# A change to a kernel

A Trainium2 kernel in Tile. Each change is traced through the code before it is run; then its result is given, and at the end why.

## The inputs

From the reference program:

~~~python
D_MODEL = 1024
BATCH = 1
SEQ = 512
DEPTH = 2
HEAD_DIM = 64
CONV_CH = 256
CONV_K = 31
SC_CH = 256
SC_K = 3
SWA_Q_HEADS = 4
SWA_KV_HEADS = 2
WINDOW = 128
BLOCK = 128
FOX_HEADS = 4
N_BUCKETS = 32
MAX_DISTANCE = 128
D_FF = 2816
N_BRANCH = 4
EPS = 1e-6
NEG_INF = -1e30
SWA_COLS = (SWA_Q_HEADS + 2 * SWA_KV_HEADS) * HEAD_DIM
FOX_COLS = 3 * FOX_HEADS * HEAD_DIM + FOX_HEADS
_SIZES = (CONV_CH, CONV_CH,
          SC_CH, SC_CH, SC_CH,
          SWA_Q_HEADS * HEAD_DIM, SWA_KV_HEADS * HEAD_DIM, SWA_KV_HEADS * HEAD_DIM,
          FOX_HEADS * HEAD_DIM, FOX_HEADS * HEAD_DIM, FOX_HEADS * HEAD_DIM, FOX_HEADS,
          N_BRANCH * D_MODEL)
SPLITS = tuple(int(s) for s in np.cumsum(_SIZES)[:-1])
IN_COLS = int(sum(_SIZES))
kernel_name = "hybrid_gated_conformer_shortconv_swa_fox"
_drawn_inputs = setup_inputs
def setup_inputs(seed: int = 0) -> dict:
    key = jax.random.key(seed)
    ks = jax.random.split(key, 32)
    L, D = DEPTH, D_MODEL
    return {
        "x": _normal(ks[0], (BATCH, SEQ, D), 1.0),
        "rel_bias": _normal(ks[1], (N_BUCKETS, SWA_Q_HEADS), 0.5),
        "ffn1_norm": 1.0 + _normal(ks[2], (L, D), 0.05),
        "ffn1_w_gate": _normal(ks[3], (L, D, D_FF), D ** -0.5),
        "ffn1_w_up": _normal(ks[4], (L, D, D_FF), D ** -0.5),
        "ffn1_w_down": _normal(ks[5], (L, D_FF, D), D_FF ** -0.5),
        "mix_norm": 1.0 + _normal(ks[6], (L, D), 0.05),
        "w_in": _normal(ks[7], (L, D, IN_COLS), D ** -0.5),
        "b_forget": 3.0 + _normal(ks[8], (L, FOX_HEADS), 0.5),
        "conf_dw": _normal(ks[9], (L, CONV_K, CONV_CH), CONV_K ** -0.5),
        "conf_dw_b": _normal(ks[10], (L, CONV_CH), 0.02),
        "conf_ln_g": 1.0 + _normal(ks[11], (L, CONV_CH), 0.05),
        "conf_ln_b": _normal(ks[12], (L, CONV_CH), 0.02),
        "conf_w_out": _normal(ks[13], (L, CONV_CH, D), CONV_CH ** -0.5),
        "sc_conv": _normal(ks[14], (L, SC_K, SC_CH), SC_K ** -0.5),
        "sc_w_out": _normal(ks[15], (L, SC_CH, D), SC_CH ** -0.5),
        "swa_q_norm": 1.0 + _normal(ks[16], (L, HEAD_DIM), 0.05),
        "swa_k_norm": 1.0 + _normal(ks[17], (L, HEAD_DIM), 0.05),
        "swa_sink": _normal(ks[18], (L, SWA_Q_HEADS), 0.5),
        "swa_w_o": _normal(ks[19], (L, SWA_Q_HEADS * HEAD_DIM, D), (SWA_Q_HEADS * HEAD_DIM) ** -0.5),
        "fox_q_norm": 1.0 + _normal(ks[20], (L, HEAD_DIM), 0.05),
        "fox_k_norm": 1.0 + _normal(ks[21], (L, HEAD_DIM), 0.05),
        "fox_w_o": _normal(ks[22], (L, FOX_HEADS * HEAD_DIM, D), (FOX_HEADS * HEAD_DIM) ** -0.5),
        "w_out": _normal(ks[23], (L, D, D), D ** -0.5),
        "ffn2_norm": 1.0 + _normal(ks[24], (L, D), 0.05),
        "ffn2_w_gate": _normal(ks[25], (L, D, D_FF), D ** -0.5),
        "ffn2_w_up": _normal(ks[26], (L, D, D_FF), D ** -0.5),
        "ffn2_w_down": _normal(ks[27], (L, D_FF, D), D_FF ** -0.5),
    }
def setup_inputs(seed=0):
    import zlib
    import numpy as np
    out = dict(_drawn_inputs(seed))
    spreads = {}
    factors = {'conf_dw_b': 3.4,
     'conf_ln_b': 7.088,
     'swa_q_norm': 8.0,
     'swa_k_norm': 8.0,
     'swa_sink': 29.626,
     'fox_q_norm': 6.609,
     'fox_k_norm': 5.872}
    for name, (base, spread) in spreads.items():
        noise = np.random.default_rng([zlib.crc32(name.encode()), seed]).standard_normal(out[name].shape)
        drawn = base * np.exp(spread * noise) if base else spread * noise
        out[name] = __import__('jax').numpy.asarray(drawn.astype(out[name].dtype))
    for name, factor in factors.items():
        out[name] = (out[name] * factor).astype(out[name].dtype)
    return out
~~~

## The kernel

This version passes the check below.

~~~python
from collections import deque
from contextlib import ExitStack
import numpy as np
import concourse.bass as bass
from concourse import mybir
F32 = mybir.dt.float32
F32R = mybir.dt.float32r
BF16 = mybir.dt.bfloat16
I32 = mybir.dt.int32
AF = mybir.ActivationFunctionType
ALU = mybir.AluOpType
AX = mybir.AxisListType
P = 128
S = 512
NB = 4
D = 1024
KD = 8
FF = 2816
NF = 22
HALVES = ((0, 12), (12, 22))
EPS = 1e-6
NEG = -1e30
O_N1, O_NM, O_N2 = 0, 8, 16
O_DW = 24
O_DWB = O_DW + 62
O_LNG = O_DWB + 2
O_LNB = O_LNG + 2
O_SC = O_LNB + 2
O_AQ = O_SC + 6
O_AK, O_FQ, O_FK = O_AQ + 1, O_AQ + 2, O_AQ + 3
O_SK = O_AK + 3
O_BF = O_SK + 4
NPAR = O_BF + 4
C_ONE = 0
C_ID = 128
C_TRI = 256
C_CM = 768
C_M = 896
C_1 = 902
C_HALF = 903
C_OH = 905
C_NEG = C_OH + 384
NCST = C_NEG + 384
SWA_PAIRS = ((0, 2), (1, 3))
NMM = 4
ZORDER = ("ca0", "cb0", "ca1", "cb1", "aq0", "sc0", "aq1", "sx0", "ak", "sb0", "V",
          "sc1", "fq0", "sx1", "fq1", "sb1", "fk0", "fk1")
def _trunk(tc, xin, wst, wv, par, relb, cst, out):
    nc = tc.nc
    ctx = ExitStack()
    sb = ctx.enter_context(tc.tile_pool(name="sb", bufs=1))
    psp = ctx.enter_context(tc.tile_pool(name="ps", bufs=1, space=bass.MemoryType.PSUM))
    uid = [0]
    def T(shape, dt, tag, bufs=1):
        uid[0] += 1
        return sb.tile(shape, dt, tag=tag, bufs=bufs, name=f"{tag}_{uid[0]}")
    def PSM():
        uid[0] += 1
        return psp.tile([P, S], F32, tag="mm", bufs=NMM, name=f"mm_{uid[0]}")
    def PSB():
        uid[0] += 1
        return psp.tile([P, S], F32, tag="bg", bufs=8 - NMM, name=f"bg_{uid[0]}")
    def TP():
        return T([P, S], F32, "tp", 4)
    def SP():
        return T([P, S], F32, "sp", 3)
    def SM(n):
        return T([P, n], F32, f"sm{n}", 6)
    def LT(i, dt=F32R):
        return T([P, S], dt, f"L{i}")
    def f(ap):
        return ap.bitcast(F32)
    active, waiting, small = [], deque(), deque()
    def step(g):
        try:
            next(g)
            return True
        except StopIteration:
            return False
    def spawn(g):
        if step(g):
            active.append(g)
    def tick(start=0, nsmall=0):
        active[:] = [g for g in list(active) if step(g)]
        for _ in range(start):
            if waiting:
                spawn(waiting.popleft())
        for _ in range(nsmall):
            if small:
                small.popleft()()
    V, A = nc.vector, nc.scalar
    mm = nc.tensor.matmul
    def stt(o, i0, s, i1, a, b):
        V.scalar_tensor_tensor(out=o, in0=i0, scalar=s, in1=i1, op0=a, op1=b)
    def ts(o, i0, s1, s2, a, b=None):
        if b is None:
            V.tensor_scalar(out=o, in0=i0, scalar1=s1, scalar2=None, op0=a)
        else:
            V.tensor_scalar(out=o, in0=i0, scalar1=s1, scalar2=s2, op0=a, op1=b)
    x = [T([P, S], F32, f"x{k}") for k in range(KD)]
    pt_ = T([P, 2 * NPAR], F32, "par")
    ct = T([P, C_OH], F32, "cst")
    nc.sync.dma_start(pt_, par)
    ones = ct[:, C_ONE:C_ONE + P]
    one = ct[:, C_1:C_1 + 1]
    half = ct[:, C_HALF:C_HALF + 2]
    ident = ct[:, C_ID:C_ID + P]
    tri = ct[:, C_TRI:C_TRI + S]
    def cm(i):
        return ct[:, C_M + i:C_M + i + 1]
    def pc(l, o, n=1):
        return pt_[:, l * NPAR + o:l * NPAR + o + n]
    nchunk = wst.shape[0]
    sched = []
    ci = 0
    per_ffn = 2 * NF + 2 * (NF // 2)
    n_mix_head = ZORDER.index("V")
    n_mix_tail = len(ZORDER) - 1 - n_mix_head + 4 * (2 + 8) + 8
    for l in range(2):
        n1 = per_ffn + n_mix_head
        for _ in range(n1):
            sched.append(("w", ci))
            ci += 1
        for kc in range(4):
            sched.append(("v", l * 4 + kc))
        for _ in range(n_mix_tail + per_ffn):
            sched.append(("w", ci))
            ci += 1
    assert ci == nchunk
    loaded = deque()
    pos = [0]
    AHEAD = 2
    def load_one():
        kind, i = sched[pos[0]]
        pos[0] += 1
        n = 1024 if kind == "w" else 776
        src = wst[i] if kind == "w" else wv[i]
        st = T([P, n], F32, "ws", 2)
        wh = T([P, n], F32R, "wh", 3)
        wl = T([P, n], F32R, "wl", 3)
        nc.sync.dma_start(st, src)
        split(wh, wl, st)
        loaded.append((wh, wl))
    def load_first():
        ts_ = []
        for i in range(2):
            pos[0] += 1
            ts_.append((T([P, 1024], F32, "ws", 2), T([P, 1024], F32R, "wh", 3), T([P, 1024], F32R, "wl", 3)))
        nc.sync.dma_start(x[0], xin[:, 0, :])
        for h in range(2):
            sl = slice(512 * h, 512 * h + 512)
            for i in range(2):
                nc.sync.dma_start(ts_[i][0][:, sl], wst[i, :, sl])
            for k in (1, 2, 3) if h == 0 else (4, 5, 6, 7):
                nc.sync.dma_start(x[k], xin[:, k, :])
        nc.sync.dma_start(ct, cst[:, 0:C_OH])
        norm_split(st, 0)
        for h in range(2):
            sl = slice(512 * h, 512 * h + 512)
            for t in ts_:
                split(t[1][:, sl], t[2][:, sl], t[0][:, sl])
            for k in (1, 2, 3) if h == 0 else (4, 5, 6, 7):
                norm_split(st, k)
        loaded.extend(t[1:] for t in ts_)
        spawn(norm_end(st))
    def nextw():
        while len(loaded) <= AHEAD and pos[0] < len(sched):
            load_one()
        return loaded.popleft()
    def kt(w, c=P):
        return [t.rearrange("p (k c) -> p k c", c=c) for t in w]
    def mm3(ps, w, xx, first, last):
        mm(ps, lhsT=w[0], rhs=xx[0], start=first, stop=False)
        mm(ps, lhsT=w[0], rhs=xx[1], start=False, stop=False)
        mm(ps, lhsT=w[1], rhs=xx[0], start=False, stop=last)
    def split(o_hi, o_lo, src):
        A.copy(o_hi, src)
        V.tensor_sub(o_lo, src, f(o_hi))
    def rsq(v, n):
        r, t = SM(n), SM(n)
        ri = r.bitcast(I32)
        ts(ri, v.bitcast(I32), 1, None, ALU.logical_shift_right)
        ts(ri, ri, -1, 0x5F3759DF, ALU.mult, ALU.add)
        for _ in range(3):
            stt(t, r, -0.5, r, ALU.mult, ALU.mult)
            V.tensor_mul(t, t, v)
            stt(r, t, 1.5, r, ALU.add, ALU.mult)
        return r
    def row_factor(src, scale, eps, res):
        ps = PSB()
        for j in range(NB):
            mm(ps[:, j:j + 1], lhsT=src[:, j * P:(j + 1) * P], rhs=one, start=True, stop=True)
        v = SM(NB)
        ts(v, ps[:, 0:NB], scale, eps, ALU.mult, ALU.add)
        r = rsq(v, NB)
        yield
        ps = PSB()
        for j in range(NB):
            nc.tensor.transpose(ps[:, j * P:(j + 1) * P], r[:, j:j + 1].to_broadcast([P, P]), ident)
        A.copy(res, ps)
    class Norm:
        pass
    def norm_begin(l, off):
        st = Norm()
        st.l, st.off, st.x = l, off, []
        st.ss = None
        return st
    def norm_split(st, k):
        g = pc(st.l, st.off + k)
        hi = T([P, S], F32R, f"xh{k}")
        lo = T([P, S], F32R, f"xl{k}")
        A.activation(hi, x[k], AF.Identity, scale=g)
        stt(lo, x[k], g, f(hi), ALU.mult, ALU.subtract)
        st.x.append((hi, lo))
        norm_sq(st, k)
    def norm_sq(st, k):
        if st.ss is None:
            st.ss = LT(24, F32)
            A.activation(st.ss, x[k], AF.Square)
        else:
            sq = TP()
            A.activation(sq, x[k], AF.Square)
            V.tensor_add(st.ss, st.ss, sq)
    def norm_end(st):
        st.rb = LT(28, F32)
        yield
        yield from row_factor(st.ss, 1.0 / D, EPS, st.rb)
    def renorm(st):
        st.x = []
        for k in range(KD):
            y = TP()
            hi = T([P, S], F32R, f"xh{k}")
            lo = T([P, S], F32R, f"xl{k}")
            stt(y, x[k], pc(st.l, st.off + k), st.rb, ALU.mult, ALU.mult)
            split(hi, lo, y)
            st.x.append((hi, lo))
    def proj(st, w, ps):
        for k in range(KD):
            mm3(ps, (w[0][:, k, :], w[1][:, k, :]), st.x[k], k == 0, k == KD - 1)
    def proj2(st, wa, pa, wb, pb):
        for k in range(KD):
            for w, ps in ((wa, pa), (wb, pb)):
                mm3(ps, (w[0][:, k, :], w[1][:, k, :]), st.x[k], k == 0, k == KD - 1)
            if k in (4, 6):
                tick()
    def down(hs, mg, nk, after):
        pss = [PSM() for _ in range(4)]
        for kc in range(nk):
            w = kt(nextw(), S)
            for c in range(4):
                for kk in range(2):
                    mm3(pss[c], (w[0][:, kk, c * P:(c + 1) * P], w[1][:, kk, c * P:(c + 1) * P]),
                        hs[2 * kc + kk], kc == 0 and kk == 0, kc == nk - 1 and kk == 1)
                if kc == nk - 1:
                    after(4 * mg + c, pss[c])
    def ffn(st, nxt, fin=None, first=False):
        for hi_, (t0, t1) in enumerate(HALVES):
            hs = []
            def hidden(t, pg, pu, rb):
                sg, us = TP(), TP()
                V.tensor_mul(sg, pg, rb)
                A.activation(sg, sg, AF.Silu)
                V.tensor_mul(us, pu, rb)
                V.tensor_mul(us, us, sg)
                i = 2 * (t - t0)
                h, hl = LT(i), LT(i + 1)
                split(h, hl, us)
                hs.append((h, hl))
            for t in range(t0, t1):
                wg, wu = kt(nextw()), kt(nextw())
                pg, pu = PSM(), PSM()
                if t < 1:
                    proj2(st, wg, pg, wu, pu)
                else:
                    proj(st, wg, pg)
                    proj(st, wu, pu)
                if first and t == 0:
                    spawn(setup())
                hidden(t, pg, pu, st.rb)
                tick()
            last = hi_ == 1
            def after(d, ps):
                if last and fin is not None and d == KD - 1:
                    for c in (slice(0, 256), slice(256, S)):
                        stt(x[d][:, c], ps[:, c], 0.5, x[d][:, c], ALU.mult, ALU.add)
                        fin(d, c)
                    return
                stt(x[d], ps, 0.5, x[d], ALU.mult, ALU.add)
                if last and nxt is not None:
                    norm_split(nxt, d)
                if last and fin is not None:
                    fin(d, slice(0, S))
            for mg in range(2):
                down(hs, mg, (t1 - t0) // 2, after)
            if last and nxt is not None:
                spawn(norm_end(nxt))
    idb = T([P, P], BF16, "idb")
    cmb = T([P, P], BF16, "cmb")
    bias = T([P, 4, 256], F32, "bias")
    def setup():
        V.tensor_copy(idb, ident)
        V.tensor_copy(cmb, ct[:, C_CM:C_CM + P])
        rt = T([32, 4], F32, "rt")
        nc.gpsimd.dma_start(rt, relb)
        oh = TP()
        nc.gpsimd.dma_start(oh[0:32, 0:384], cst[0:32, C_OH:C_OH + 384])
        ng = TP()
        nc.gpsimd.dma_start(ng[0:4, 0:384], cst[0:4, C_NEG:C_NEG + 384])
        yield
        yield
        ps = PSB()
        mm(ps[0:4, 0:384], lhsT=rt, rhs=oh[0:32, 0:384], start=True, stop=True)
        br = TP()
        V.tensor_add(br[0:4, 0:384], ps[0:4, 0:384], ng[0:4, 0:384])
        scr = tc.dram_tile([4, P * 385], F32, name="toep")
        dst = bass.AP(tensor=scr.tensor, offset=scr.offset, ap=[[P * 385, 4], [385, P], [1, 384]])
        nc.gpsimd.dma_start(dst, br[0:4, 0:384].rearrange("p (o c) -> p o c", o=1).to_broadcast([4, P, 384]))
        src = bass.AP(tensor=scr.tensor, offset=scr.offset + 127, ap=[[384, P], [P * 385, 4], [1, 256]])
        nc.gpsimd.dma_start(bias, src)
    def mixer(l, st, nxt):
        cacc = [None, None]
        uu = [None, None]
        def conv_tap(c, j):
            def go():
                w, src = pc(l, O_DW + c * 31 + j), uu[c][:, j:j + S]
                if j == 0:
                    cacc[c] = T([P, S], F32, f"cacc{c}")
                    A.activation(cacc[c], src, AF.Identity, bias=pc(l, O_DWB + c), scale=w)
                else:
                    stt(cacc[c], src, w, cacc[c], ALU.mult, ALU.add)
            return go
        def glu(c, pa, pb):
            sg, ca = TP(), TP()
            V.tensor_mul(ca, pa, st.rb)
            if c == 0:
                V.tensor_mul(sg, pb, st.rb)
                A.activation(sg, sg, AF.Sigmoid)
            else:
                A.activation(sg, pb, AF.Sigmoid)
            u = T([P, 30 + S], F32, f"u{c}")
            uu[c] = u
            V.memset(u[:, 0:30], 0.0)
            V.tensor_mul(u[:, 30:30 + S], ca, sg)
            small.extend(conv_tap(c, j) for j in range(31))
            if c == 1:
                small.append(lambda: spawn(layernorm()))
        confT = []
        def layernorm():
            q0, q1, r = SP(), SP(), SP()
            V.tensor_add(q0, cacc[0], cacc[1])
            yield
            ps = PSB()
            mm(ps, lhsT=ones, rhs=q0, start=True, stop=True)
            for c in range(2):
                stt(cacc[c], ps, -4.0, cacc[c], ALU.mult, ALU.add)
            A.activation(q0, cacc[0], AF.Square)
            A.activation(q1, cacc[1], AF.Square)
            V.tensor_add(q0, q0, q1)
            yield
            yield from row_factor(q0, 1.0 / 256, EPS, r)
            for c in range(2):
                y, sg = TP(), TP()
                V.tensor_mul(y, cacc[c], r)
                ts(y, y, pc(l, O_LNG + c), pc(l, O_LNB + c), ALU.mult, ALU.add)
                A.activation(sg, y, AF.Sigmoid)
                V.tensor_mul(y, y, sg)
                hi, lo = LT(20 + 2 * c), LT(21 + 2 * c)
                split(hi, lo, y)
                confT.append((hi, lo))
                yield
        def qk_norm(ps, isq, zs, v, i, n, done):
            sq = TP()
            A.copy(zs[i], ps)
            A.activation(sq, ps, AF.Square)
            yield
            pb = PSB()
            for j in range(NB):
                mm(pb[:, 2 * j:2 * j + 2], lhsT=sq[:, j * P:(j + 1) * P], rhs=half, start=True, stop=True)
            c = 1.0 if isq else 1.0 / 64
            ts(v[:, 8 * i:8 * i + 8], pb[:, 0:8], c, 64 * c * EPS, ALU.mult, ALU.add)
            if i == n - 1:
                r = rsq(v, 8 * n)
                for k in range(n):
                    rr = SP()
                    A.copy(rr.rearrange("p (h c) -> p h c", c=64),
                           r[:, 8 * k:8 * k + 8].rearrange("p (h o) -> p h o", o=1).to_broadcast([P, 8, 64]))
                    yield
                    ps = PSB()
                    for j in range(NB):
                        nc.tensor.transpose(ps[:, j * P:(j + 1) * P], rr[:, j * P:(j + 1) * P], ident)
                    done(k, zs[k], ps)
        def qk_apply(z, off, ps, res):
            t = TP()
            stt(t, z, pc(l, off), ps, ALU.mult, ALU.mult)
            split(res[0], res[1], t)
            return res
        bq, bk = T([P, S], F32R, "bq"), T([P, S], F32R, "bk")
        def forget():
            z = fl.rearrange("p j h -> p (j h)")
            ab, e, w, t = SM(16), SM(16), SM(16), SM(16)
            ts(ab, z, -1.0, None, ALU.mult)
            V.tensor_tensor(out=ab, in0=ab, in1=z, op=ALU.min)
            A.activation(e, ab, AF.Exp)
            ts(w, e, 1.0, None, ALU.add)
            A.activation(t, w, AF.Ln)
            stt(e, w, -1.0, e, ALU.add, ALU.subtract)
            V.reciprocal(w, w)
            V.tensor_mul(e, e, w)
            V.tensor_sub(t, t, e)
            stt(t, z, 0.0, t, ALU.min, ALU.subtract)
            lg = T([P, NB, 4, 32], F32, "L25")
            V.memset(lg, 0.0)
            t3 = t.rearrange("p (j h o) -> p j h o", j=NB, o=1)
            for c in range(4):
                ts(lg[:, :, :, c:c + 1], t3, 1.0 if c < 2 else -1.0, None, ALU.mult)
            yield
            yield
            ps = PSB()
            for j in range(NB):
                mm(ps[:, j * P:], lhsT=lg[:, j].rearrange("p h c -> p (h c)"), rhs=tri[:, 0:S - j * P],
                   start=j == 0, stop=j == NB - 1)
            hi, lo = LT(24), TP()
            A.copy(hi, ps)
            V.tensor_sub(lo, ps, f(hi))
            for o, m in ((bq, 0), (bk, 3)):
                t = TP()
                ts(t, lo, cm(m + 1), cm(m + 2), ALU.mult, ALU.add)
                stt(o, f(hi), cm(m), t, ALU.mult, ALU.add)
        fo = [(None, None), (None, None)]
        ptile = {}
        def fox_unit(h, i):
                t, r = h // 2, slice(64 * (h % 2), 64 * (h % 2) + 64)
                W = (i + 1) * P
                N = max(W, 256)
                qs_, hb = slice(i * P, (i + 1) * P), slice(32 * h, 32 * h + 4)
                ps = PSB()
                (qh, ql), (kh, kl) = fq[t], fk[t]
                mm(ps[:, 0:N], lhsT=qh[r, qs_], rhs=kh[r, 0:N], start=True, stop=False)
                mm(ps[:, qs_], lhsT=idb, rhs=cmb, start=False, stop=False)
                mm(ps[:, 0:N], lhsT=qh[r, qs_], rhs=kl[r, 0:N], start=False, stop=False)
                mm(ps[:, 0:N], lhsT=ql[r, qs_], rhs=kh[r, 0:N], start=False, stop=False)
                mm(ps[:, 0:N], lhsT=bq[hb, qs_], rhs=bk[hb, 0:N], start=False, stop=True,
                   tile_position=(32 * h, 0))
                nm, sm = SM(1), SM(1)
                V.tensor_reduce(nm, ps[:, 0:W], AX.X, ALU.max, negate=True)
                p = SP()
                A.activation(p[:, 0:W], ps[:, 0:W], AF.Exp, bias=nm, accum_out=sm)
                V.reciprocal(sm, sm)
                A.activation(p[:, 0:W], p[:, 0:W], AF.Identity, scale=sm)
                yield
                if i == 0:
                    ptile["h"] = T([P, 2048], F32R, "pth").rearrange("p (q j c) -> p q j c", q=4, j=4)
                    ptile["l"] = T([P, 2048], F32R, "ptl").rearrange("p (q j c) -> p q j c", q=4, j=4)
                    V.memset(f(ptile["h"][:, 2, 3, :]), 0.0)
                    V.memset(f(ptile["l"][:, 2, 3, :]), 0.0)
                pT = PSB()
                for j in range(i + 1):
                    nc.tensor.transpose(pT[:, j * P:(j + 1) * P], p[:, j * P:(j + 1) * P], ident)
                split(ptile["h"][:, i, 0:i + 1, :].rearrange("p j c -> p (j c)"),
                      ptile["l"][:, i, 0:i + 1, :].rearrange("p j c -> p (j c)"), pT[:, 0:W])
        def fox_out(h):
                yield
                t, r = h // 2, slice(64 * (h % 2), 64 * (h % 2) + 64)
                if h % 2 == 0:
                    fo[t] = (LT(16 + 2 * t), LT(17 + 2 * t))
                ps = PSB()
                for j in range(NB):
                    q0 = min(j, 2)
                    v0, v1 = (z[:, j, P + t * P:P + (t + 1) * P] for z in (vh, vl))
                    p0, p1 = ptile["h"][:, q0:, j, :], ptile["l"][:, q0:, j, :]
                    o = ps[:, q0 * P:]
                    mm(o, lhsT=v0, rhs=p0, start=j == 0, stop=False)
                    mm(o, lhsT=v0, rhs=p1, start=False, stop=False)
                    mm(o, lhsT=v1, rhs=p0, start=False, stop=j == NB - 1)
                split(fo[t][0][r, :], fo[t][1][r, :], ps[r, :])
        aq, ak = [], [None]
        so = [(None, None), (None, None)]
        stile = {}
        nsk = SM(4)
        ts(nsk, pc(l, O_SK, 4), -1.0, None, ALU.mult)
        def swa_unit(pr, n):
                W = P if n == 0 else 256
                nb = W // P
                qs_ = slice(n * P, (n + 1) * P)
                c0 = max(n - 1, 0) * P
                (qh, ql), (kh, kl) = aq[pr], ak[0]
                s = SP().rearrange("p (h k) -> p h k", h=2)
                for hf in range(2):
                    r = slice(64 * hf, 64 * hf + 64)
                    ps = PSB()
                    mm3(ps[:, 0:256], (qh[r, qs_], ql[r, qs_]), (kh[r, c0:c0 + 256], kl[r, c0:c0 + 256]),
                        True, True)
                    V.tensor_add(s[:, hf, 0:W], ps[:, 0:W], bias[:, 2 * pr + hf, 256 - W:256])
                mx, es, sm = SM(2), SM(2), SM(2)
                V.tensor_reduce(mx, s[:, :, 0:W], AX.X, ALU.max, negate=True)
                V.tensor_tensor(out=mx, in0=mx, in1=nsk[:, 2 * pr:2 * pr + 2], op=ALU.min)
                for hf in range(2):
                    h1 = slice(hf, hf + 1)
                    A.activation(es[:, h1], pc(l, O_SK + 2 * pr + hf), AF.Exp, bias=mx[:, h1])
                    A.activation(s[:, hf, 0:W], s[:, hf, 0:W], AF.Exp, bias=mx[:, h1], accum_out=sm[:, h1])
                V.tensor_add(sm, sm, es)
                V.reciprocal(sm, sm)
                for hf in range(2):
                    A.activation(s[:, hf, 0:W], s[:, hf, 0:W], AF.Identity, scale=sm[:, hf:hf + 1])
                yield
                yield
                if n == 0:
                    stile["h"] = T([P, 2048], F32R, "pth").rearrange("p (h s c) -> p h s c", h=2, s=8)
                    stile["l"] = T([P, 2048], F32R, "ptl").rearrange("p (h s c) -> p h s c", h=2, s=8)
                    V.memset(f(stile["h"][:, :, 6, :]), 0.0)
                    V.memset(f(stile["l"][:, :, 6, :]), 0.0)
                pT = PSB()
                for hf in range(2):
                    for b in range(nb):
                        nc.tensor.transpose(pT[:, hf * W + b * P:hf * W + (b + 1) * P],
                                            s[:, hf, b * P:(b + 1) * P], ident)
                sl = (slice(0, 1), slice(1, 3), slice(3, 5), slice(5, 8, 2))[n]
                split(stile["h"][:, :, sl, :], stile["l"][:, :, sl, :],
                      pT[:, 0:2 * W].rearrange("p (h b c) -> p h b c", h=2, b=nb))
        def swa_out(pr):
                yield
                yield
                so[pr] = (LT(26 + 2 * pr), LT(27 + 2 * pr))
                for hf in range(2):
                    r = slice(64 * hf, 64 * hf + 64)
                    ps = PSB()
                    for n_, j in enumerate((0, 2, 1, 3)):
                        q0 = min(j, 2) * P
                        v0, v1 = vh[:, j, 0:P], vl[:, j, 0:P]
                        p0 = stile["h"][:, hf, 2 * j:2 * j + 2, :]
                        p1 = stile["l"][:, hf, 2 * j:2 * j + 2, :]
                        o = ps[:, q0:q0 + 256]
                        mm(o, lhsT=v0, rhs=p0, start=n_ == 0, stop=False, skip_group_check=True)
                        mm(o, lhsT=v0, rhs=p1, start=False, stop=False, skip_group_check=True)
                        mm(o, lhsT=v1, rhs=p0, start=False, stop=n_ >= 2, skip_group_check=True)
                    split(so[pr][0][r, :], so[pr][1][r, :], ps[r, :])
        QK_A, QK_F = ("aq0", "aq1", "ak"), ("fq0", "fq1", "fk0", "fk1")
        zp = {}
        fq, fk = [None] * 2, [None] * 2
        scT = []
        vh, vl = T([P, NB, 384], F32R, "vh"), T([P, NB, 384], F32R, "vl")
        fl = T([P, NB, 4], F32, "fl")
        va, vf = T([P, 24], F32, "va"), T([P, 32], F32, "vf")
        def values():
            pv = [PSM() for _ in range(NB)]
            for kc in range(4):
                w = kt(nextw(), 388)
                for j in range(NB):
                    sl = slice(j * P, (j + 1) * P)
                    for kk in range(2):
                        xh, xl = st.x[2 * kc + kk]
                        mm3(pv[j][:, 0:388], (xh[:, sl], xl[:, sl]), (w[0][:, kk, :], w[1][:, kk, :]),
                            kc == 0 and kk == 0, kc == 3 and kk == 1)
                tick(1, 2)
            for j in range(NB):
                split(vh[:, j, :], vl[:, j, :], pv[j][:, 0:384])
                V.tensor_add(fl[:, j, :], pv[j][:, 384:388], pc(l, O_BF, 4))
            spawn(forget())
        za, zf = [], []
        def done_a(k, z, ps):
            res = qk_apply(z, O_AK if k == 2 else O_AQ, ps, (LT(16 + 2 * k), LT(17 + 2 * k)))
            if k < 2:
                aq.append(res)
                return
            ak[0] = res
            for pr in range(2):
                waiting.extend(swa_unit(pr, n) for n in range(NB))
                waiting.append(swa_out(pr))
        def done_f(k, z, ps):
            res = qk_apply(z, O_FQ if k < 2 else O_FK, ps, (LT(8 + 2 * k), LT(9 + 2 * k)))
            (fq, fk)[k // 2][k % 2] = res
            if k == 3:
                for h in range(4):
                    waiting.extend(fox_unit(h, i) for i in range(NB))
                    waiting.append(fox_out(h))
        def evacuate(z, ps):
            c = int(z[-1]) if z[-1].isdigit() else 0
            if z in ("ca0", "ca1"):
                zp[z] = ps
            elif z in ("cb0", "cb1"):
                glu(c, zp[f"ca{c}"], ps)
            elif z in QK_A:
                i = QK_A.index(z)
                za.append(LT(i, F32))
                spawn(qk_norm(ps, i < 2, za, va, i, 3, done_a))
            elif z in QK_F:
                i = QK_F.index(z)
                zf.append(LT(3 + i, F32))
                spawn(qk_norm(ps, i < 2, zf, vf, i, 4, done_f))
            elif z in ("sc0", "sc1"):
                su = T([P, 2 + S], F32, "su")
                zp["su"] = su
                V.memset(su[:, 0:2], 0.0)
                A.copy(su[:, 2:2 + S], ps)
            elif z in ("sx0", "sx1"):
                su = zp["su"]
                V.tensor_mul(su[:, 2:2 + S], su[:, 2:2 + S], ps)
            else:
                su, t = zp["su"], TP()
                A.activation(t, su[:, 0:S], AF.Identity, scale=pc(l, O_SC + 3 * c))
                for j in (1, 2):
                    stt(t, su[:, j:j + S], pc(l, O_SC + 3 * c + j), t, ALU.mult, ALU.add)
                V.tensor_mul(t, t, ps)
                hi, lo = LT(22 + 2 * c), LT(23 + 2 * c)
                split(hi, lo, t)
                scT.append((hi, lo))
        wa, wb = kt(nextw()), kt(nextw())
        pa, pb_ = PSM(), PSM()
        proj2(st, wa, pa, wb, pb_)
        evacuate("ca0", pa)
        evacuate("cb0", pb_)
        for z in ZORDER[2:]:
            if z == "V":
                values()
                continue
            w, ps = kt(nextw()), PSM()
            proj(st, w, ps)
            if z == "ca1":
                renorm(st)
            evacuate(z, ps)
            tick(1, 2)
        mg_ = [None] * KD
        mT = []
        mslots = (8, 10, 12, 14, 16, 18, 26, 28)
        def branch(ops, kind, rates):
            for mg in range(2):
                wo = kt(nextw(), S)
                for c in range(4):
                    d = 4 * mg + c
                    w, pg, pp = kt(nextw()), PSM(), PSM()
                    proj(st, w, pg)
                    for kk in range(2):
                        mm3(pp, (wo[0][:, kk, c * P:(c + 1) * P], wo[1][:, kk, c * P:(c + 1) * P]),
                            ops[kk], kk == 0, kk == 1)
                    sg = TP()
                    A.activation(sg, pg, AF.Tanh, scale=0.5)
                    if kind == 0:
                        mg_[d] = LT(d, F32)
                        stt(mg_[d], sg, 1.0, pp, ALU.add, ALU.mult)
                    else:
                        stt(sg, sg, 1.0, pp, ALU.add, ALU.mult)
                        V.tensor_add(mg_[d], mg_[d], sg)
                    if kind == 3:
                        hi, lo = LT(mslots[d]), LT(mslots[d] + 1)
                        split(hi, lo, mg_[d])
                        mT.append((hi, lo))
                    tick(*rates)
        branch(scT, 0, (2, 1))
        branch(so, 1, (2, 1))
        while waiting:
            tick(2)
        branch(fo, 2, (0, 4))
        while active:
            tick(0, 9)
        branch(confT, 3, (0, 0))
        def after(d, ps):
            stt(x[d], ps, 0.5, x[d], ALU.mult, ALU.add)
            norm_split(nxt, d)
        for mg in range(2):
            down(mT, mg, 4, after)
        spawn(norm_end(nxt))
    warm = T([P, S], BF16, "sp", 3)
    V.memset(warm, 0.0)
    A.activation(SM(1), warm[:, 0:1], AF.Silu)
    ps = PSB()
    for _ in range(13):
        mm(ps, lhsT=warm[:, 0:P], rhs=warm, start=True, stop=True)
    st = norm_begin(0, O_N1)
    load_first()
    for l in range(2):
        sm_ = norm_begin(l, O_NM)
        ffn(st, sm_, first=l == 0)
        s2 = norm_begin(l, O_N2)
        mixer(l, sm_, s2)
        if l == 0:
            st = norm_begin(1, O_N1)
            ffn(s2, st)
        else:
            ffn(s2, None, lambda d, c: nc.sync.dma_start(out[:, d, c], x[d][:, c]))
    ctx.close()
def _buckets():
    d = np.arange(P)
    big = 16 + (np.log(np.maximum(d, 1).astype(np.float32) / np.float32(16))
                / np.float32(np.log(8.0)) * np.float32(16)).astype(np.int32)
    return np.where(d < 16, d, np.minimum(big, 31))
def _constants():
    c = np.zeros((P, NCST), np.float32)
    p = np.arange(P)
    c[:, C_ONE:C_ONE + P] = 1.0 / D
    c[:, C_ID:C_ID + P] = np.eye(P)
    c[:, C_TRI:C_TRI + P] = p[:, None] <= p[None]
    c[:, C_TRI + P:C_TRI + S] = 1.0
    c[:, C_CM:C_CM + P] = np.where(p[None] <= p[:, None], 0.0, NEG)
    r = p % 32
    for i, m in enumerate((r == 0, r == 1, (r == 2) | (r == 3), r == 2, r == 3, (r == 0) | (r == 1))):
        c[:, C_M + i] = m
    c[:, C_1] = 1.0
    c[:64, C_HALF] = 1.0
    c[64:, C_HALF + 1] = 1.0
    b = _buckets()
    for e in range(384):
        dist = 255 - e
        if 0 <= dist < P:
            c[b[dist], C_OH + e] = 1.0
        else:
            c[:, C_NEG + e] = NEG
    return c
def _tiles_k8(w):
    n = w.shape[1] // P
    return w.reshape(KD, P, n, P).transpose(2, 1, 0, 3).reshape(n, P, 1024)
def _tiles_k2(w):
    kc = w.shape[0] // 256
    return w.reshape(kc, 2, P, 2, S).transpose(3, 0, 2, 1, 4).reshape(2, kc, P, 1024)
def _arrays(i):
    chunks, vals = [], []
    def ffn(l, n):
        g, u = _tiles_k8(i[f"ffn{n}_w_gate"][l]), _tiles_k8(i[f"ffn{n}_w_up"][l])
        d = _tiles_k2(i[f"ffn{n}_w_down"][l])
        for t0, t1 in HALVES:
            for t in range(t0, t1):
                chunks.extend([g[t], u[t]])
            for mg in range(2):
                chunks.extend(d[mg, t0 // 2:t1 // 2])
    par = []
    rep = lambda a: np.broadcast_to(a[None], (P, a.shape[0]))
    col = lambda a: np.tile(a, 2)[:, None]
    for l in range(2):
        w = i["w_in"][l]
        ffn(l, 1)
        sl = lambda a, n=P: np.arange(a, a + n)
        cols = {"ak": sl(1536)}
        for c in range(2):
            for z, o in (("ca", 0), ("cb", 256), ("sb", 512), ("sc", 768), ("sx", 1024), ("fq", 1792), ("fk", 2048)):
                cols[f"{z}{c}"] = sl(o + P * c)
            cols[f"aq{c}"] = np.concatenate([sl(1280 + 64 * h, 64) for h in SWA_PAIRS[c]])
        chunks.extend(_tiles_k8(w[:, np.concatenate([cols[z] for z in ZORDER if z != "V"])]))
        wv = w[:, np.concatenate([sl(1664), sl(2304, 256), sl(2560, 4)])]
        vals.append(wv.reshape(4, 2, P, 388).transpose(0, 2, 1, 3).reshape(4, P, 776))
        gates = _tiles_k8(w[:, 2564:])
        so = i["swa_w_o"][l].reshape(4, 64, D)[[0, 2, 1, 3]].reshape(256, D)
        for b, wo in ((1, i["sc_w_out"][l]), (2, so), (3, i["fox_w_o"][l]), (0, i["conf_w_out"][l])):
            o = _tiles_k2(wo)
            for mg in range(2):
                chunks.append(o[mg, 0])
                chunks.extend(gates[b * 8 + 4 * mg:b * 8 + 4 * mg + 4])
        o = _tiles_k2(i["w_out"][l])
        for mg in range(2):
            chunks.extend(o[mg])
        ffn(l, 2)
        par += [i["ffn1_norm"][l].reshape(KD, P).T, i["mix_norm"][l].reshape(KD, P).T,
                i["ffn2_norm"][l].reshape(KD, P).T]
        par += [i["conf_dw"][l][:, c * P:(c + 1) * P].T for c in range(2)]
        par += [i[n][l].reshape(2, P).T for n in ("conf_dw_b", "conf_ln_g", "conf_ln_b")]
        par += [i["sc_conv"][l][:, c * P:(c + 1) * P].T for c in range(2)]
        par += [col(i[n][l]) for n in ("swa_q_norm", "swa_k_norm", "fox_q_norm", "fox_k_norm")]
        par += [rep(i["swa_sink"][l][[0, 2, 1, 3]]), rep(i["b_forget"][l])]
    return {
        "xin": i["x"][0].T.reshape(KD, P, S).transpose(1, 0, 2),
        "wst": np.stack(chunks),
        "wv": np.concatenate(vals),
        "par": np.concatenate(par, axis=1),
        "relb": i["rel_bias"][:, [0, 2, 1, 3]],
        "cst": _constants(),
    }
def kernel(**inputs):
    import concourse.bacc as _bacc
    import concourse.tile as _tile
    from concourse.bass_utils import run_bass_kernel_spmd as _run
    nc = _bacc.Bacc("TRN2", target_bir_lowering=False, num_devices=1)
    arrays, args = {}, []
    for name, a in _arrays({k: np.asarray(v) for k, v in inputs.items()}).items():
        a = np.ascontiguousarray(a)
        arrays[name] = a
        args.append(nc.dram_tensor(name, a.shape, mybir.dt.from_np(a.dtype), kind="ExternalInput").ap())
    args.append(nc.dram_tensor("out", (P, KD, S), F32, kind="ExternalOutput").ap())
    with _tile.TileContext(nc) as tc:
        _trunk(tc, *args)
    r = _run(nc, [arrays], core_ids=[0])
    got = r.results[0]["out"]
    return np.ascontiguousarray(got.transpose(1, 0, 2).reshape(D, S).T)[None]
~~~

## The check

Each version is built for the chip and then run in the instruction-level simulator with its race detector on. The run must end, and the outputs must be finite and agree with the reference within bounds. A version can fail by a data race, a semaphore race, a deadlock, NaN or inf, wrong values, a read of memory that it has not written, or a refusal by the build. The simulator fills memory that was never written with NaN and refuses most reads of bytes that still belong to an earlier tile. Tile gives a tile its slot at its first write; tiles of one tag take their slots in the order in which the code first writes them, while other ready work may be reordered; a deadlock over slots is found when the kernel is built.

## Change 1, to the kernel above

~~~diff
--- before.py
+++ after.py
@@ -42,7 +42,7 @@
 C_NEG = C_OH + 384
 NCST = C_NEG + 384
 SWA_PAIRS = ((0, 2), (1, 3))
-NMM = 4
+NMM = 3
 ZORDER = ("ca0", "cb0", "ca1", "cb1", "aq0", "sc0", "aq1", "sx0", "ak", "sb0", "V",
           "sc1", "fq0", "sx1", "fq1", "sb1", "fk0", "fk1")
 def _trunk(tc, xin, wst, wv, par, relb, cst, out):
~~~

### Trace

1. The diff has one hunk: `NMM = 4` becomes `NMM = 3`. It touches two PSUM tags. `PSM()` allocates tag "mm" with `bufs=NMM`, now 3 slots. `PSB()` allocates tag "bg" with `bufs=8 - NMM`, now 5 slots. Each tile is `[P, S]` F32, 512 × 4 = 2048 bytes, one bank. No shape, semaphore or index changes.

2. Space: 3 + 5 = 8 banks of 2 KiB, which is the 16 KiB per partition that the Trainium skill gives for PSUM. The total is unchanged, so space gives no refusal.

3. Which code holds more than three "mm" tiles at once? The users are `down`, `ffn` (pg, pu), `values`, the mixer's `pa, pb_`, the `ZORDER` loop and `branch` (pg, pp).

4. `ffn`, first trip: `pg, pu = PSM(), PSM()`, two tiles, written by `proj2` and read by `hidden`. With t=1 two more follow, the first into the third slot and the second into the slot of the first pg. That slot is released after `V.tensor_mul(sg, pg, rb)`. `rb` is `st.rb`, written by `norm_end` through `row_factor`, which uses PSB and is advanced by ticks.

5. Is `st.rb` written before `hidden` reads it in code order at t=0? `proj2` ticks at k=4 and k=6. `spawn(norm_end(st))` runs to the first yield; tick one runs the row sums and rsq to its yield; tick two runs the transposes and `A.copy(res, ps)`. These come before `hidden(...)`, as before the change. They need "bg" slots only, so two "mm" tiles in three slots suffice.

6. `down` begins `pss = [PSM() for _ in range(4)]`. The first writes occur at kc=0, in order c=0, 1, 2, 3: `mm3(pss[c], ...)` with `first` true at kk=0. The last use of pss[0] is at `kc == nk - 1`, through `after(4 * mg + c, pss[c])`. In the first half, `(t1 - t0) // 2` = 12 // 2 = 6, so nk = 6.

7. Slots at kc=0: pss[0], pss[1] and pss[2] take the three slots, once the earlier pg and pu are read. pss[3] needs a fourth slot at its first write, still within kc=0. A slot frees only when pss[0] is released, after its accumulation at kc=5 and the `stt(x[d], ps, ...)` read.

8. Can the scheduler reach pss[0]'s kc=5 matmuls before pss[3]'s first write? TensorE work that is ready may be reordered, and the pss[0] matmuls at kc=1..5 do not depend on pss[3] as data. They do need weights. `nextw()` supplies tag "wh" with bufs 3 and "wl" with bufs 3. The kc=0 weight tile is read by c=3's matmuls too, so it is not released until pss[3] is written.

9. Weights run by hand: the kc=0, kc=1 and kc=2 chunks can occupy the three "wh" slots. The chunk for kc=3 needs the slot of kc=0, whose release depends on all its readers, including `mm3(pss[3], w[..kk, 3*P:4*P], ...)` at kc=0. That matmul waits for a "mm" slot, which waits for pss[0] at kc=5, which waits for the kc=5 chunk, which waits for the kc=0 slot. The cycle is closed. Even a scheduler free to run later matmuls early stops at kc=2 of six.

10. Could any other "mm" slot be freed? All three are held by pss[0..2], each needing kc=5. No other user holds one that could be released. The "bg" tag is a separate pool of slots, so its extra bank gives nothing to "mm". The cycle therefore holds on every schedule, already in layer 0's first FFN, half 0, mg=0.

11. `values`: `pv = [PSM() for _ in range(NB)]` has the same form. Four accumulators stay open over kc=0..3 and are read only after the loop by `split(vh[:, j, :], ...)`. Four value chunks pass through the three "wh" slots, and the kc=3 chunk waits for kc=0's release by j=3. The same cycle appears here too, later in the program.

12. `branch`: pg and pp, two tiles per d, three slots. pp of d and pg of d+1 wait only on `A.activation(sg, pg, ...)` and the `stt` with pp. `glu`: pa (ca1) is held until cb1, two tiles. Both fit in three slots.

13. "bg" with five slots: more than before, so nothing there becomes tighter. Accumulation groups remain one per bank, so `first_mm` clearing affects no other tile.

14. Ranking: the fault met first is the slot cycle in `down`, certain on every schedule. Slot waits are found while the kernel is built, so no simulated values arise. The forecast is a deadlock reported at build time.

Verdict before the run: it deadlocks (chance of passing: 2 in 100).

### Result

The version deadlocked.

~~~text
DeadlockException: Deadlock detected!
Tile su_589_3347 (needed by I-3348, InstMemset from kernel.py::593) is waiting for a slot of tag 'su' of pool 'sb' (bufs=1); all of that tag's slots are held by su_500_2852.
Tile pth_646_3653 (needed by I-3655, InstMemset from kernel.py::510) is waiting for a slot of tag 'pth' of pool 'sb' (bufs=1); all of that tag's slots are held by pth_571_3249.
Tile ptl_647_3654 (needed by I-3656, InstMemset from kernel.py::511) is waiting for a slot of tag 'ptl' of pool 'sb' (bufs=1); all of that tag's slots are held by ptl_572_3250.
Tile u0_1889_10927 (needed by I-10928, InstMemset from kernel.py::342) is waiting for a slot of tag 'u0' of pool 'sb' (bufs=1); all of that tag's slots are held by u0_452_2653.
Tile u1_1925_11047 (needed by I-11048, InstMemset from kernel.py::342) is waiting for a slot of tag 'u1' of pool 'sb' (bufs=1); all of that tag's slots are held by u1_488_2773.
Tile wh_210_1118 (needed by I-1121, InstTensorCopy from kernel.py::177) is waiting for a slot of tag 'wh' of pool 'sb' (bufs=3); all of that tag's slots are held by wh_191_1012, wh_194_1018, wh_207_1088.
Tile mm_205_1086 (needed by I-1111, InstMatmult from kernel.py::173) is waiting for a slot of tag 'mm' of pool 'ps' (bufs=3); all of that tag's slots are held by mm_202_1083, mm_203_1084, mm_204_1085.
Tile ws_215_1177 (needed by I-1180, InstDMACopy from kernel.py::141) is waiting for a slot of tag 'ws' of pool 'sb' (bufs=2); all of that tag's slots are held by ws_209_1117, ws_212_1147.
If the tiles on a line above must be live at the same time, raise bufs= for their tag or give some of them another tag.
  line 776, in kernel: with _tile.TileContext(nc) as tc:
~~~

## Trying a fix

Steps 6 to 9 already found this: mm_205_1086 is `pss[3]`, mm_202_1083 to mm_204_1085 are `pss[0]` to `pss[2]`, and wh_210_1118 is the chunk blocked behind three "wh" tiles. Step 11's `values` has the same slip. The fourth accumulator of each can take "bg"'s added bank.

~~~diff
--- before.py
+++ after.py
@@ -245,5 +245,5 @@
                 tick()
     def down(hs, mg, nk, after):
-        pss = [PSM() for _ in range(4)]
+        pss = [PSM() for _ in range(NMM)] + [PSB() for _ in range(4 - NMM)]
         for kc in range(nk):
             w = kt(nextw(), S)
@@ -543,5 +543,5 @@
         va, vf = T([P, 24], F32, "va"), T([P, 32], F32, "vf")
         def values():
-            pv = [PSM() for _ in range(NB)]
+            pv = [PSM() for _ in range(NMM)] + [PSB() for _ in range(NB - NMM)]
             for kc in range(4):
                 w = kt(nextw(), 388)
~~~

Each group of four now takes three "mm" banks and one "bg" bank, so the ring of waits is gone, and the split stays 3 and 5. While `values` ticks, its long-lived "bg" tile leaves four slots, as many as before the change; background tiles are read before their generator yields. All other "mm" users hold at most two. The remaining risk is an altered schedule that shows some unseen ordering fault, which weighs little. Chance of passing: 93 in 100.

The patched version passed the check.

The run confirms that both groups of four fit as three "mm" tiles and one "bg" tile; it was not run on a chip. The patch cures the fault and keeps the split of 3 and 5. It gives up part of the change: during `down` and `values` the background work has four "bg" slots, not five. Neither hunk was run alone, so that `values` needs its hunk rests on the reading in step 11 and not on a run.

## Why change 1 failed

The rule, that a tile waits for a slot of its tag at its first write, comes from the check's text and the message. A group of accumulators that stay open across one loop therefore needs as many slots as it has tiles, unless one of them can finish before the last is first written. Before the change, `NMM = 4` gave "mm" exactly the four slots that `down` and `values` hold open, and that protected both.

On a chip. The build stops while the instructions are being ordered, so no program exists and nothing reaches a chip.

The trace in hindsight. The forecast was right. Steps 6 to 10 decided it: four open accumulators, three slots, and six chunks through three weight slots. Step 13's "Accumulation groups remain one per bank" is not exact: `row_factor` and `qk_norm` each put four closed groups into one bank. Its conclusion stands, because no two tiles share a bank.

The second fault named, in step 11, `pv = [PSM() for _ in range(NB)]`, was not run as its own failure; the patched version, which takes the fourth of these tiles from "bg", does not have it.

To carry over. When a change lowers the `bufs` of a PSUM tag, count the tiles of that tag kept open across one accumulation loop, and check whether a rotating weight tag of fewer slots than the loop has chunks closes the cycle.
